# A change to a kernel

A Trainium2 kernel in Tile for eight cores. Each change is traced through the code before it is run; then its result is given, and at the end why.

## The inputs

From the reference program:

~~~python
D_MODEL = 1024
BATCH = 1
SEQ = 2048
DEPTH = 1
CTX_LEN = 256
GRID_W = 64
EPS = 1e-6
NEG_INF = -1e30
GDN_HEADS = 4
GDN_DK = 128
GDN_DV = 128
GDN_QKV = GDN_HEADS * (2 * GDN_DK + GDN_DV)
GDN_WIDTH = GDN_HEADS * GDN_DV
SHORT_CONV = 5
CHUNK = 64
ATT_HEADS = 8
ATT_KV_HEADS = 2
ATT_GROUP = ATT_HEADS // ATT_KV_HEADS
ATT_HD = 64
ATT_WIDTH = ATT_HEADS * ATT_HD
ATT_KV_WIDTH = ATT_KV_HEADS * ATT_HD
WINDOW = 128
ATT_BLOCK = 128
ROPE_BASE = 10000.0
AXIS_DIM = ATT_HD // 2
STATE_SIZES = (GDN_QKV, 2 * GDN_HEADS, 2 * GDN_HEADS, ATT_KV_WIDTH, ATT_KV_WIDTH)
REST_SIZES = (GDN_WIDTH, ATT_WIDTH, ATT_WIDTH, D_MODEL, D_MODEL)
N_STATE = GDN_QKV + 4 * GDN_HEADS + 2 * ATT_KV_WIDTH
N_IN = N_STATE + GDN_WIDTH + 2 * ATT_WIDTH + 2 * D_MODEL
kernel_name = 'hybrid_gdn_swa_prefix_dit'
_drawn_inputs = setup_float32
def setup_float32(seed: int = 0) -> dict:
    key = jax.random.key(0)
    ks = jax.random.split(key, 18)
    f32 = jnp.float32
    def nrm(k, shape, s):
        return jax.random.normal(k, shape, f32) * s
    x = nrm(ks[0], (BATCH, SEQ, D_MODEL), 1.0)
    c = nrm(ks[1], (BATCH, D_MODEL), 1.0)
    ctx = nrm(ks[2], (BATCH, CTX_LEN, D_MODEL), 1.0)
    c_ctx = nrm(ks[3], (D_MODEL,), 1.0)
    norm_w = 1.0 + nrm(ks[4], (DEPTH, D_MODEL), 0.02)
    w_mod = nrm(ks[5], (DEPTH, D_MODEL, 3 * D_MODEL), 0.5 * D_MODEL ** -0.5)
    b_mod = nrm(ks[6], (DEPTH, 3 * D_MODEL), 0.01)
    w_in = nrm(ks[7], (DEPTH, D_MODEL, N_IN), D_MODEL ** -0.5)
    conv_w = nrm(ks[8], (DEPTH, SHORT_CONV, GDN_QKV), SHORT_CONV ** -0.5)
    a_log = jnp.log(jax.random.uniform(ks[9], (DEPTH, 2, GDN_HEADS), f32, 1.0, 16.0))
    dt = jnp.exp(jax.random.uniform(ks[10], (DEPTH, 2, GDN_HEADS), f32, math.log(1e-3), math.log(1e-1)))
    dt_bias = dt + jnp.log(-jnp.expm1(-dt))
    gdn_norm_w = 1.0 + nrm(ks[11], (DEPTH, GDN_DV), 0.02)
    q_norm_w = 1.0 + nrm(ks[12], (DEPTH, ATT_HD), 0.02)
    k_norm_w = 1.0 + nrm(ks[13], (DEPTH, ATT_HD), 0.02)
    sink = nrm(ks[14], (DEPTH, ATT_HEADS), 0.5)
    w_proj_a = nrm(ks[15], (DEPTH, GDN_WIDTH, D_MODEL), GDN_WIDTH ** -0.5)
    w_proj_b = nrm(ks[16], (DEPTH, ATT_WIDTH, D_MODEL), ATT_WIDTH ** -0.5)
    w_out = nrm(ks[17], (DEPTH, D_MODEL, D_MODEL), D_MODEL ** -0.5)
    return {'x': x, 'c': c, 'ctx': ctx, 'c_ctx': c_ctx, 'norm_w': norm_w, 'w_mod': w_mod,
            'b_mod': b_mod, 'w_in': w_in, 'conv_w': conv_w, 'a_log': a_log, 'dt_bias': dt_bias,
            'gdn_norm_w': gdn_norm_w, 'q_norm_w': q_norm_w, 'k_norm_w': k_norm_w, 'sink': sink,
            'w_proj_a': w_proj_a, 'w_proj_b': w_proj_b, 'w_out': w_out}
def setup_float32(seed=0):
    import zlib
    import numpy as np
    out = dict(_drawn_inputs(seed))
    spreads = {}
    factors = {'ctx': 7.737,
     'c_ctx': 3.769,
     'norm_w': 8.0,
     'b_mod': 8.0,
     'a_log': 3.843,
     'gdn_norm_w': 8.0,
     'q_norm_w': 8.0,
     'k_norm_w': 8.0,
     'sink': 8.0}
    for name, (base, spread) in spreads.items():
        noise = np.random.default_rng([zlib.crc32(name.encode()), seed]).standard_normal(out[name].shape)
        drawn = base * np.exp(spread * noise) if base else spread * noise
        out[name] = jnp.asarray(drawn.astype(out[name].dtype))
    for name, factor in factors.items():
        out[name] = (out[name] * factor).astype(out[name].dtype)
    return out
def setup_inputs():
    return {k: jnp.asarray(v).astype(jnp.bfloat16) for k, v in setup_float32(0).items()}
~~~

## The kernel

This version passes the check below. Parts that the changes do not touch are left out, as marked.

~~~python
import numpy as np
import ml_dtypes
from concourse import mybir
import concourse.bass as bass
from concourse.libnrt import PhysicalAddress, get_dma_mask_from_physical, logical_to_physical_core_id
F32 = mybir.dt.float32
BF = mybir.dt.bfloat16
FP = mybir.dt.float16
U16 = mybir.dt.uint16
ALU = mybir.AluOpType
ACT = mybir.ActivationFunctionType
AX = mybir.AxisListType
GROUPS = [list(range(8))]
NEG = -1.0e30
def input_shard_spec():
    mesh = ("core_a", "core_b", "hbm")
    return {"w_mod": (None, None, mesh), "b_mod": (None, mesh)}
def _tables():
    bf = ml_dtypes.bfloat16
    i = np.arange(128)
    r, c = i[:, None], i[None, :]
    t = {}
    ident = np.eye(128)
    rev = ident[::-1]
    perm = np.stack([ident if p < 4 else rev for p in range(8)]).astype(np.float16)
# ... lines 26 to 56 left out
    for p in range(8):
        for w in range(4):
            lt = p % 4 + 4 - 4 * (w % 2)
            tok = 128 * (lt if p < 4 else 15 - lt) + i
            for ax, pos in ((0, tok // 64), (1, tok % 64)):
# ... lines 62 to 66 left out
                rope[p, :, w, 1, o + 16:o + 32] = np.sin(ang)
    sv = np.zeros((8, 128, 2), np.float32)
    sv[4:, :, 0] = 1.0
    sv[:4, :, 1] = 1.0
    def raw16(a, lead):
        return np.ascontiguousarray(a).view(np.uint16).reshape(a.shape[:lead] + (-1,))
    id8 = np.broadcast_to(ident.astype(np.float16), (8, 128, 128))
    t["a"] = np.concatenate([raw16(perm, 2), raw16(id8, 2), raw16(sv, 2)], 2)
    t["b"] = np.concatenate([raw16(cb, 1), raw16(lvs, 1)], 1)
    t["p"] = np.concatenate([raw16(rope.astype(np.float32), 2), raw16(am, 2)], 2)
    return t
def kernel(tc, ins, outs):
    nc = tc.nc
    out = outs[0]
    tab = {k: nc.inline_tensor(v, name="tab_" + k) for k, v in _tables().items()}
    pid = nc.partition_id()
    s = pid // 4
    h = pid % 4
    x, w_in = ins["x"], ins["w_in"]
    from contextlib import ExitStack
    es = ExitStack()
    P1 = es.enter_context(tc.sbuf_pool(name="p1", bufs=1))
    PX = es.enter_context(tc.sbuf_pool(name="px", bufs=3))
    PS = es.enter_context(tc.psum_pool(name="ps", bufs=1))
    PR = es.enter_context(tc.sbuf_pool(name="pr", bufs=1))
    PY = es.enter_context(tc.sbuf_pool(name="py", bufs=1))
    def ps_a(shape, dt=F32):
        return PS.tile(shape, dt, tag="a", bufs=4, name="psa")
    def ps_b(shape, dt=F32):
        return PS.tile(shape, dt, tag="b", bufs=1, name="psb")
    def ps_d(shape, dt=F32):
        return PS.tile(shape, dt, tag="d", bufs=1, name="psd")
    def ps_s(shape, dt=F32):
        return PS.tile(shape, dt, tag="a", bufs=4, name="pss")
    V, A, T, G, S = nc.vector, nc.scalar, nc.tensor, nc.gpsimd, nc.sync
    cT = P1.tile([128, 2, 8], BF, name="cT")
    S.dma_start(out=cT[:, 0, :], in_=ins["c"][0, :].rearrange("(p k) -> p k", p=128))
    A.dma_start(out=cT[:, 1, :], in_=ins["c_ctx"].rearrange("(p k) -> p k", p=128))
    wmod = PR.tile([128, 8, 384], BF, name="wmod", offset=41792)
    S.dma_start(out=wmod[:], in_=ins["w_mod"][0].rearrange("(p k) n -> p k n", p=128))
    bmod = P1.tile([128, 3], BF, name="bmod")
    A.dma_start(out=bmod[:], in_=ins["b_mod"][0].rearrange("(m p) -> p m", p=128))
    nw = P1.tile([128, 8], BF, name="nw")
    A.dma_start(out=nw[:], in_=ins["norm_w"][0, :].rearrange("(k p) -> p k", p=128))
    ta = P1.tile([128, 260], U16, name="ta")
    S.dma_start(out=ta[:], in_=tab["a"][bass.ds(pid, 1)].rearrange("o p f -> p (o f)"))
    perm, ident = ta[:, 0:128].bitcast(FP), ta[:, 128:256].bitcast(FP)
    sv = ta[:, 256:260].bitcast(F32)
    xw2 = P1.tile([128, 2, 1024], BF, name="xw2")
    nx = [0]
    def load_x(src):
        t = PY.tile([128, 1024], FP, name="xt%d" % nx[0], offset=2048 * (nx[0] % 8))
        nx[0] += 1
        S.dma_start(out=t[:].bitcast(BF), in_=src)
        return t
    xts = {}
    for i in range(2):
        xts["c%d" % i] = load_x(ins["ctx"][0, bass.ds(128 * i + s * (128 - 256 * i), 128), :])
    for i in range(4):
        xts["l%d" % i] = load_x(x[0, bass.ds(128 * i + s * (1920 - 256 * i), 128), :])
    wi = w_in[0].rearrange("(k p) n -> p k n", p=128)
    wq = PR.tile([128, 8, 3, 128], BF, name="wq", offset=33600)
    for m in range(3):
        S.dma_start(out=wq[:, :, m, :], in_=wi[:, :, bass.ds(h * 128 + 512 * m, 128)])
    cw = P1.tile([128, 5, 3], BF, name="cw")
    for m in range(3):
        S.dma_start(out=cw[:, :, m:m + 1],
                    in_=ins["conv_w"][0, :, bass.ds(h * 128 + 512 * m, 128)].rearrange("t (p o) -> p t o", o=1))
    wbd = P1.tile([128, 8, 16], BF, name="wbd")
    S.dma_start(out=wbd[:], in_=wi[:, :, 1536:1552])
    for i in range(4, 6):
        xts["l%d" % i] = load_x(x[0, bass.ds(128 * i + s * (1920 - 256 * i), 128), :])
    tb = P1.tile([128, 1920], U16, name="tb")
    S.dma_start(out=tb[:], in_=tab["b"][:])
    cb = tb[:, 0:1024].bitcast(BF).rearrange("p (a b) -> p a b", a=8)
    Mgt, Mlt, Mle, Mge, ones, identb, NEG1, NEG2 = [cb[:, i, :] for i in range(8)]
    lv = tb[:, 1024:1920].bitcast(FP).rearrange("p (d l c) -> p d l c", d=2, l=7)
    ald = P1.tile([128, 2, 8], BF, name="ald")
    S.dma_start(out=ald[:, 0, :], in_=ins["a_log"].rearrange("o a b -> (o a b)").partition_broadcast(128))
    S.dma_start(out=ald[:, 1, :], in_=ins["dt_bias"].rearrange("o a b -> (o a b)").partition_broadcast(128))
    for j in range(2):
        lt = h + 4 - 4 * j
        S.dma_start(out=xw2[:, j, :], in_=x[0, bass.ds(128 * ((lt + s * (15 - 2 * lt)) % 16), 128), :])
    own = []
    for j in range(2):
        t = PY.tile([128, 1024], FP, name="xt%d" % nx[0], offset=2048 * (nx[0] % 8))
        nx[0] += 1
        own.append((xw2[:, j, :], t[:]))
    for i in range(6, 9):
        xts["l%d" % i] = load_x(x[0, bass.ds(128 * i + s * (1920 - 256 * i), 128), :])
    wza = PR.tile([128, 8, 128], BF, name="wza", offset=39744)
    S.dma_start(out=wza[:], in_=wi[:, :, bass.ds(h * 128 + 1808, 128)])
    gnw = P1.tile([128, 128], BF, name="gnw")
    S.dma_start(out=gnw[:], in_=ins["gdn_norm_w"][0, :].partition_broadcast(128))
    tp = P1.tile([128, 1536], U16, name="tp")
    S.dma_start(out=tp[:], in_=tab["p"][bass.ds(pid, 1)].rearrange("o p f -> p (o f)"))
    rope = tp[:, 0:1024].bitcast(F32).rearrange("p (w t e) -> p w t e", w=4, t=2)
    am = tp[:, 1024:1536].bitcast(BF).rearrange("p (j b c) -> p j b c", j=2, b=2)
    qkw = P1.tile([128, 2, 64], BF, name="qkw")
    S.dma_start(out=qkw[:, 0, :], in_=ins["q_norm_w"][0, :].partition_broadcast(128))
    S.dma_start(out=qkw[:, 1, :], in_=ins["k_norm_w"][0, :].partition_broadcast(128))
    snk = P1.tile([128, 8], BF, name="snk")
    S.dma_start(out=snk[:], in_=ins["sink"][0, :].partition_broadcast(128))
    silc = P1.tile([128, 2, 8], F32, name="silc")
    A.activation(silc[:], cT[:], ACT.Tanh, scale=0.5)
    silb = P1.tile([128, 2, 8], BF, name="silb")
    sil2 = P1.tile([128, 2, 8], F32, name="sil2")
    V.scalar_tensor_tensor(sil2[:], silc[:], 1.0, cT[:], ALU.add, ALU.mult)
    V.tensor_scalar(silb[:], sil2[:], 0.5, None, ALU.mult)
    pm = ps_a([128, 3, 2])
    for m in range(3):
        for k in range(8):
            T.matmul(pm[:, m, :], wmod[:, k, m * 128:(m + 1) * 128], silb[:, :, k], start=(k == 0), stop=(k == 7))
    mine = P1.tile([128, 6], F32, name="mine")
    V.tensor_tensor(mine[:].rearrange("p (m t) -> p m t", t=2), pm[:], bmod[:].unsqueeze(2).to_broadcast([128, 3, 2]), ALU.add)
    mods = P1.tile([128, 8, 6], F32, name="mods")
    with tc.collective(replica_groups=GROUPS, shared_outs=[mods[:]], sems=1) as cc:
        inc = cc.remote_dma_broadcast_einops(mods[:], mine[:], remote_sem=cc.sems[0], repeat="R p f -> S p R f")
        cc.wait_inc(cc.sems[0], inc, acquire=[mods[:]])
    mv = mods[:].rearrange("p r (m t) -> p (r m) t", t=2)
    ssq = P1.tile([128, 16], F32, name="ssq")
    rs = P1.tile([128, 16], F32, name="rs")
    mhalf = P1.tile([128, 16], F32, name="mhalf")
    G.memset(mhalf[:], -0.5)
    def rsqrt(dst, src, eps, e):
        G.tensor_scalar(dst, src, eps, None, ALU.add)
        G.tensor_tensor(dst, dst, e, ALU.pow)
    def norm_group(tiles, j0):
        n = len(tiles)
        for i, (src, dst) in enumerate(tiles):
            col = ssq[:, j0 + i:j0 + i + 1]
            junk = PX.tile([128, 1024], BF, name="junk", tag="w8", bufs=2)
            A.activation(junk[:], src, ACT.Square, scale=1.0 / 32.0, accum_out=col)
        rsqrt(rs[:, j0:j0 + n], ssq[:, j0:j0 + n], 1e-6, mhalf[:, 0:n])
        for i, (src, dst) in enumerate(tiles):
            V.tensor_scalar(dst, src, rs[:, j0 + i:j0 + i + 1], None, ALU.mult)
        return [dst for src, dst in tiles]
    def in_place(*names):
        return [(xts[nm][:].bitcast(BF), xts[nm][:]) for nm in names]
    def ps_c(shape, dt=F32):
        return PS.tile(shape, dt, tag="c", bufs=2, name="psq")
    hT = PR.tile([128, 8, 11, 128], FP, name="hT", offset=0)
    hN = P1.tile([128, 8, 2, 128], FP, name="hN")
    flip = [0]
    def evict_affine(dst, src, k, t):
        flip[0] ^= 1
        if flip[0]:
            A.activation(dst, src, ACT.Identity, scale=scl[:, k, t:t + 1], bias=mv[:, k, t:t + 1])
        else:
            V.tensor_scalar(dst, src, scl[:, k, t:t + 1], mv[:, k, t:t + 1], ALU.mult, ALU.add)
    def transposes(dst, tiles, lo, pmat, t, ps):
        n = len(tiles)
        for k in range(8):
            p = ps([128, n, 128], FP)
            for i in range(n):
                T.transpose(p[:, i, :], tiles[i][:, k * 128:(k + 1) * 128], pmat)
            evict_affine(dst[:, k, lo:lo + n, :], p[:], k, t)
    raw = PR.tile([128, 3, 1028], FP, name="raw", offset=22528)
    rawc = PR.tile([128, 2, 260], FP, name="rawc", offset=28704)
    G.memset(raw[:, :, 0:2], 0.0)
    G.memset(rawc[:, :, 0:2], 0.0)
    G.memset(rawc[:, :, 258:260], 0.0)
    def qkv_group(g, ps):
        for m in (1, 2, 0):
            p = ps([128, 512])
            for k in range(8):
                T.matmul(p[:], wq[:, k, m, :], hT[:, k, 2 + 4 * g:6 + 4 * g, :].rearrange("p a b -> p (a b)"),
                         start=(k == 0), stop=(k == 7))
            A.activation(raw[:, m, 2 + 512 * g:514 + 512 * g], p[:], ACT.Copy)
    dg = PR.tile([128, 5, 3, 128], FP, name="dg", offset=29760)
    def conv_weights():
        wsel = P1.tile([128, 5, 3], F32, name="wsel")
        wtmp = P1.tile([128, 5, 3], F32, name="wtmp")
        for tap in range(5):
            V.tensor_scalar(wtmp[:, tap, :], cw[:, 4 - tap, :], sv[:, 0:1], 0.5, ALU.mult, ALU.mult)
            V.tensor_scalar(wsel[:, tap, :], cw[:, tap, :], sv[:, 1:2], 0.5, ALU.mult, ALU.mult)
        V.tensor_tensor(wsel[:], wsel[:], wtmp[:], ALU.add)
        for tap in range(5):
            for m in range(3):
                V.tensor_scalar(dg[:, tap, m, :], ident, wsel[:, tap, m:m + 1], None, ALU.mult)
    z = P1.tile([128, 10, 3, 128], FP, name="z", tag="z")
    qk = z
    eps2 = P1.tile([128, 2, 5], F32, name="eps2")
    G.memset(eps2[:, 0, :], 128e-6)
    G.memset(eps2[:, 1, :], 1e-6)
    rn = P1.tile([128, 2, 10], F32, name="rn")
    def conv_chunk(c, ps):
        m0 = 1 if c < 2 else 0
        p = ps([128, 3, 128])
        for m in range(m0, 3):
            for tap in range(5):
                src = rawc[:, m - 1, c * 128 + tap:c * 128 + tap + 128] if c < 2 else \
                    raw[:, m, (c - 2) * 128 + tap:(c - 2) * 128 + tap + 128]
                T.matmul(p[:, m, :], src, dg[:, tap, m, :], start=(tap == 0), stop=(tap == 4))
        th = PX.tile([128, 3, 128], F32, name="th", tag="th2", bufs=1)
        A.activation(th[:, m0:3, :], p[:, m0:3, :], ACT.Tanh)
        V.scalar_tensor_tensor(z[:, c, m0:3, :], th[:, m0:3, :], 1.0, p[:, m0:3, :], ALU.add, ALU.mult)
    def l2(c0, c1, m0):
        n = c1 - c0
        for c in range(c0, c1):
            for m in range(m0, 2):
                sq = PX.tile([128, 128], BF, name="sq", bufs=1)
                A.activation(sq[:], z[:, c, m, :], ACT.Square, scale=1.0 if m else 128 ** 0.5, accum_out=rn[:, m, c:c + 1])
        r = rn[:, m0:2, c0:c1]
        G.tensor_tensor(r, r, eps2[:, m0:2, 0:n], ALU.add)
        G.tensor_tensor(r, r, mhalf[:, 0:n * (2 - m0)].rearrange("p (a b) -> p a b", b=n), ALU.pow)
        for m in range(m0, 2):
            V.tensor_tensor(qk[:, c0:c1, m, :], z[:, c0:c1, m, :], rn[:, m, c0:c1].unsqueeze(2).to_broadcast([128, n, 128]), ALU.mult)
    kqT = P1.tile([128, 10, 2, 128], FP, name="kqT", tag="kqT")
    def kq_transposes(c0, c1, m0, ps):
        n = c1 - c0
        p = ps([128, n, 2, 128], FP)
        for i in range(n):
            T.transpose(p[:, i, 0, :], qk[:, c0 + i, 1, :], ident)
            if m0 == 0:
                T.transpose(p[:, i, 1, :], qk[:, c0 + i, 0, :], ident)
        A.activation(kqT[:, c0:c1, 0:2 - m0, :], p[:, :, 0:2 - m0, :], ACT.Copy)
    bd = P1.tile([128, 10, 16], F32, name="bd")
    def bd_proj(c0, c1, ps):
        n = c1 - c0
        p = ps([128, n, 16])
        for i in range(n):
            for k in range(8):
                T.matmul(p[:, i, :], hT[:, k, c0 + i, :], wbd[:, k, :], start=(k == 0), stop=(k == 7))
        V.tensor_copy(bd[:, c0:c1, :], p[:])
    beta8 = P1.tile([128, 10, 8], F32, name="beta8")
    ea = P1.tile([128, 8], F32, name="ea")
    dec = P1.tile([128, 10, 8], F32, name="dec")
    sp = P1.tile([128, 10, 8], F32, name="sp")
    spb = P1.tile([128, 10, 8], F32, name="spb")
    g8 = P1.tile([128, 10, 8], F32, name="g8")
    bt = P1.tile([128, 2, 10], F32, name="bt")
    lnb = P1.tile([128, 2, 10], F32, name="lnb")
    gg = P1.tile([128, 2, 10], BF, name="gg")
    ggf = P1.tile([128, 2, 10], F32, name="ggf")
    eg = P1.tile([128, 3, 2, 10], F32, name="eg")
    egb = P1.tile([128, 2, 10], F32, name="egb")
    negE = P1.tile([128, 2, 10], F32, name="negE")
    def gate_math(c0, c1, ps):
        n = c1 - c0
        A.activation(beta8[:, c0:c1, :], bd[:, c0:c1, 0:8], ACT.Tanh, scale=0.5)
        V.tensor_scalar(beta8[:, c0:c1, :], beta8[:, c0:c1, :], 0.5, 0.5, ALU.mult, ALU.add)
        V.tensor_tensor(dec[:, c0:c1, :], bd[:, c0:c1, 8:16], ald[:, 1:2, :].to_broadcast([128, n, 8]), ALU.add)
        A.activation(sp[:, c0:c1, :], dec[:, c0:c1, :], ACT.Softplus)
        A.activation(spb[:, c0:c1, :], bd[:, c0:c1, 0:8], ACT.Softplus, scale=-1.0)
        V.tensor_tensor(g8[:, c0:c1, :], sp[:, c0:c1, :], ea[:].unsqueeze(1).to_broadcast([128, n, 8]), ALU.mult)
        for d in range(2):
            col = h + 4 * s if d == 0 else h + 4 - 4 * s
            V.tensor_copy(bt[:, d, c0:c1].unsqueeze(2), beta8[:, c0:c1, bass.ds(col, 1)])
            V.tensor_scalar(lnb[:, d, c0:c1].unsqueeze(2), spb[:, c0:c1, bass.ds(col, 1)], -1.0, None, ALU.mult)
            V.tensor_copy(gg[:, d, c0:c1].unsqueeze(2), g8[:, c0:c1, bass.ds(col, 1)])
        V.tensor_copy(ggf[:, :, c0:c1], gg[:, :, c0:c1])
        p = ps([128, 3, 2, n])
        mats = [[Mle, Mgt, ones], [Mge, Mlt, ones]]
        for q in range(3):
            for d in range(2):
                T.matmul(p[:, q, d, :], mats[d][q], gg[:, d, c0:c1], start=True, stop=True)
        A.activation(eg[:, :, :, c0:c1], p[:], ACT.Exp)
        V.tensor_scalar(negE[:, :, c0:c1], eg[:, 0, :, c0:c1], -1.0, None, ALU.mult)
        V.tensor_tensor(egb[:, :, c0:c1], eg[:, 1, :, c0:c1], bt[:, :, c0:c1], ALU.mult)
    def raw_transposes(dst, tiles, lo, pmat, ps):
        n = len(tiles)
        for k in range(8):
            p = ps([128, n, 128], FP)
            for i in range(n):
                T.transpose(p[:, i, :], tiles[i][:, k * 128:(k + 1) * 128], pmat)
            V.tensor_copy(dst[:, k, lo:lo + n, :], p[:])
    def modulate(dst, lo, n, t):
        for k in range(8):
            evict_affine(dst[:, k, lo:lo + n, :], dst[:, k, lo:lo + n, :], k, t)
    ctx_t = norm_group(in_place("c0", "c1"), 0)
    raw_transposes(hT, ctx_t, 0, perm, ps_a)
    first = norm_group(in_place("l0", "l1", "l2", "l3"), 2)
    scl = P1.tile([128, 8, 2], F32, name="scl")
    V.scalar_tensor_tensor(scl[:], mv[:, 8:16, :], 1.0, nw[:].unsqueeze(2).to_broadcast([128, 8, 2]), ALU.add, ALU.mult)
    modulate(hT, 0, 2, 1)
    transposes(hT, first, 2, perm, 0, ps_a)
    conv_weights()
    for m in range(2):
        p = ps_a([128, 256])
        for k in range(8):
            T.matmul(p[:], wq[:, k, 1 + m, :], hT[:, k, 0:2, :].rearrange("p a b -> p (a b)"), start=(k == 0), stop=(k == 7))
        A.activation(rawc[:, m, 2:258], p[:], ACT.Copy)
    A.activation(ea[:], ald[:, 0, :], ACT.Exp)
    V.tensor_scalar(ea[:], ea[:], -1.0, None, ALU.mult)
    offd = P1.tile([128, 128], FP, name="offd")
    V.tensor_scalar(offd[:], ident, -1.0, 1.0, ALU.mult, ALU.add)
    ZL = [P1.tile([128, 7, 5, 128], FP, name="ZL%d" % i, tag="ZL%d" % i) for i in range(2)]
    for d in range(2):
        for l in range(7):
            (V, G)[d].tensor_copy(ZL[d][:, l, :, :], ident.unsqueeze(1).to_broadcast([128, 5, 128]))
    half2 = norm_group(in_place("l4", "l5", "l6", "l7", "l8"), 6)
    own_t = norm_group(own, 11)
    qkv_group(0, ps_a)
    transposes(hT, half2[0:4], 6, perm, 0, ps_c)
    transposes(hT, half2[4:5], 10, perm, 0, ps_c)
    transposes(hN, own_t, 0, ident, 0, ps_b)
    conv_chunk(0, ps_a)
    conv_chunk(1, ps_a)
    for c in range(2, 5):
        conv_chunk(c, ps_a)
    bd_proj(0, 10, ps_a)
    l2(0, 2, 1)
    l2(2, 5, 0)
    gate_math(0, 10, ps_a)
    kq_transposes(0, 2, 1, ps_a)
    kq_transposes(2, 5, 0, ps_a)
    tasks = [(0, c) for c in range(10)] + [(1, c) for c in range(9, 1, -1)]
    NT = len(tasks)
    Rs = [P1.tile([128, n, 4, 128], FP, name="R%d" % i, tag="R%d" % i) for i, n in enumerate((10, 8))]
    def Rt(t):
        return Rs[t // 10][:, t % 10, :, :]
    class Lane:
        def __init__(self, ts):
            self.ts, self.d = ts, tasks[ts[0]][0]
            d, n = self.d, len(ts)
            self.n = n
            self.AW = PX.tile([128, 5, 3, 128], FP, name="AW%d" % d, tag="AW%d" % d, bufs=1)
            self.Um, self.kn, self.kd = [
                PX.tile([128, 5, 128], FP, name=nm + str(d), bufs=1) for nm in ("Um", "kn", "kd")]
            self.AT, self.Tm, self.PT = [self.AW[:, :, i, :] for i in range(3)]
        def decay(self):
            d, n, ts = self.d, self.n, self.ts
            c0 = tasks[ts[0]][1]
            gl = PX.tile([128, 5, 128], BF, name="gl", bufs=2)
            V.tensor_tensor(gl[:, 0:n, :], (Mgt, Mlt)[d].unsqueeze(1).to_broadcast([128, n, 128]),
                            ggf[:, d, c0:c0 + n].unsqueeze(2).to_broadcast([128, n, 128]), ALU.mult)
            G.tensor_copy(self.Tm[:, 0:n, :], ident.unsqueeze(1).to_broadcast([128, n, 128]))
            G.tensor_copy(self.Um[:, 0:n, :], ident.unsqueeze(1).to_broadcast([128, n, 128]))
            self.Dm = PX.tile([128, 5, 128], FP, name="Dm", tag="Dm", bufs=2)
            for b0 in range(0, n, 4):
                m = min(4, n - b0)
                p = ps_a([128, m, 128])
                for i in range(m):
                    T.matmul(p[:, i, :], gl[:, b0 + i, :], (Mle, Mge)[d], start=True, stop=False)
                    T.matmul(p[:, i, :], identb, (NEG1, NEG2)[d], start=False, stop=True)
                for i in range(m):
                    c = c0 + b0 + i
                    A.activation(self.Dm[:, b0 + i, :], p[:, i, :], ACT.Exp, bias=lnb[:, d, c:c + 1])
        def products(self, kk, cmin):
            n, c0 = self.n, tasks[self.ts[0]][1]
            for lo, hi, w in ((c0, min(2, c0 + n), 1), (max(2, c0), c0 + n, 2)):
                if lo < hi:
                    V.tensor_tensor(self.AW[:, lo - c0:hi - c0, 0:2 * w - 1:2, :], kk[:, lo - cmin:hi - cmin, 0:w, :],
                                    self.Dm[:, lo - c0:hi - c0, :].unsqueeze(2).to_broadcast([128, hi - lo, w, 128]), ALU.mult)
            dst = self.AT[:, 0:n, :]
            V.tensor_tensor(dst, dst, ident.unsqueeze(1).to_broadcast([128, n, 128]), ALU.add)
        def scaled(self):
            d, n = self.d, self.n
            c0 = tasks[self.ts[0]][1]
            for dst, by in ((self.kn, negE), (self.kd, egb)):
                G.tensor_tensor(dst[:, 0:n, :], qk[:, c0:c0 + n, 1, :], by[:, d, c0:c0 + n].unsqueeze(2).to_broadcast([128, n, 128]), ALU.mult)
        def level(self, l):
            d, n = self.d, self.n
            AT, Tm, Um, Z = self.AT, self.Tm, self.Um, ZL[self.d]
            b = 1 << l
            def first(ap):
                return ap.rearrange("p n (a w b) -> p n a w b", w=2, b=b)[:, :, :, d, :]
            def second(ap):
                return ap.rearrange("p n (a w b) -> p n a w b", w=2, b=b)[:, :, :, 1 - d, :]
            def h4(ap):
                return ap.rearrange("p n (a b) -> p n a b", b=b)
# ... lines 429 to 460 left out
        def maps(self):
# ... lines 462 to 473 left out
            for i, t in enumerate(ts):
# ... lines 475 to 479 left out
                if c >= 2:
                    qd = PX.tile([128, 128], FP, name="qd", bufs=2)
# ... lines 482 to 491 left out
    def both(lanes, l):
        gens = [ln.level(l) for ln in lanes]
        for _ in range(2):
            for g in gens:
                next(g)
    def setup(*lanes):
        cmin = min(tasks[t][1] for ln in lanes for t in ln.ts)
        kk = PX.tile([128, 5, 2, 128], FP, name="kk", bufs=1)
# ... lines 500 to 512 left out
    def run(*lanes):
        setup(*lanes)
        for l in range(7):
            both(lanes, l)
        for ln in lanes:
            ln.maps()
# ... lines 519 to 527 left out
    zs = PR.tile([128, 8, 128], FP, name="zs", offset=33600)
    thz = PR.tile([128, 8, 128], FP, name="thz", offset=30720)
    for c0 in (0, 4):
# ... lines 531 to 539 left out
    for lo, hi in ((5, 7), (7, 10)):
# ... lines 541 to 544 left out
    qks = P1.tile([128, 2, 64], F32, name="qks")
# ... lines 546 to 548 left out
    for lo, hi, r in ((0, 2, 1), (2, 4, 0)):
# ... lines 550 to 552 left out
    def weights(src, nm):
        w = PX.tile([128, 8, src.shape[2]], BF, name=nm, tag="w8", bufs=2)
        S.dma_start(out=w[:], in_=src)
        return w
    wgs = {}
    wkv = PR.tile([128, 8, 256], BF, name="wkv", offset=41792)
    S.dma_start(out=wkv[:], in_=wi[:, :, 1552:1808])
# ... lines 560 to 565 left out
    krs = P1.tile([128, 16], F32, name="krs")
    qrs = P1.tile([128, 16], F32, name="qrs")
    vv = P1.tile([128, 8, 2, 65], BF, name="vv")
    G.memset(vv[:, :, :, 64:65], 1.0)
    kr = PX.tile([128, 4, 128], F32, name="kr", tag="y1", bufs=1)
    kmine = P1.tile([128, 2, 384], BF, name="kmine")
# ... lines 572 to 583 left out
    qr = PY.tile([128, 2, 512], F32, name="qr", offset=0)
# ... lines 585 to 589 left out
    def norm_rope(E, src, n, nr, nt, g, rstd, w0, wrow, pool2, off, nm):
        t1 = PR.tile([128, n, 64], F32, name="t1" + nm, offset=22528)
        t2 = PR.tile([128, nr, 64], F32, name="t2" + nm, offset=26624)
# ... lines 593 to 607 left out
        dst = pool2.tile([128, 64 * n], FP, name=nm + "rt", **off)
# ... lines 609 to 611 left out
    kT = P1.tile([128, 2, 8, 128], FP, name="kT")
    qT = P1.tile([128, 2, 8, 128], FP, name="qT")
# ... lines 614 to 624 left out
    kall = PY.tile([128, 16, 384], BF, name="kall", offset=4096)
    with tc.collective(replica_groups=GROUPS, shared_outs=[kall[:]], sems=1, alternate_barrier_sems=True) as cc:
        inc = cc.remote_dma_broadcast_einops(kall[:].rearrange("p (r j) f -> p r (j f)", j=2), kmine[:].rearrange("p j f -> p (j f)"),
                                             remote_sem=cc.sems[0], repeat="R p f -> S p R f")
        cc.wait_inc(cc.sems[0], inc, acquire=[kall[:]])
    q = (h + 5) // 8
    for w, rank, j in ((0, 4 * s + (h + 3) % 4, 1 - (h + 3) // 4), (2, (pid + 1 + 3 * q) % 8, 0),
                       (3, 4 * s + (h + 3) % 4, 1), (5, 4 * s + (h + 1) % 4, 1 - (h + 1) // 4)):
        src = kall[:, bass.ds(2 * rank + j, 1), :].rearrange("p o f -> p (o f)")
        G.tensor_copy(kT[0:64, :, w, :], src[0:64, 0:256].bitcast(FP).rearrange("p (g e) -> p g e", g=2))
        G.tensor_copy(vv[:, w, :, 0:64], src[:, 256:384].rearrange("p (g e) -> p g e", g=2))
    o1 = PR.tile([128, 8, 128], FP, name="o1", offset=35648)
    def scan_step(t, S_prev, dst=None):
# ... lines 638 to 644 left out
        Sn = PX.tile([128, 128], BF, name="Sn", bufs=4)
# ... lines 646 to 666 left out
    smine = P1.tile([128, 128], BF, name="smine")
    s0 = P1.tile([128, 128], BF, name="s0")
    last = V.tensor_copy(smine[:], st)
    with tc.collective(replica_groups=GROUPS, shared_outs=[s0[:]], sems=1, alternate_barrier_sems=True) as cc:
        for arm in tc.SwitchCoreId([mybir.EngineType.Pool]):
# ... lines 672 to 676 left out
            cc.remote_dma(s0[:], smine[:], remote_sem=cc.sems[0], pid=to.pnc, routing_id=to.rid, dma_engine_mask=mask)
            cc.wait_inc(cc.sems[0], bin(back).count("1"), acquire=[s0[:]])
    lb.maps()
    wpa = P1.tile([128, 4, 1024], BF, name="wpa", tag="ZL0")
    S.dma_start(out=wpa[:], in_=ins["w_proj_a"][0].rearrange("(k p) n -> p k n", p=128))
    wo = []
    for i in range(2):
        w = P1.tile([128, 4, 1024], BF, name="wo%d" % i, tag=("R0", "ZL1")[i])
        S.dma_start(out=w[:], in_=ins["w_out"][0, 512 * i:512 * i + 512].rearrange("(k p) n -> p k n", p=128))
        wo.append(w)
    yall = [P1.tile([128, 8, 128], BF, name="yall0", tag="z"), PX.tile([128, 8, 128], BF, name="yall1", tag="AW0", bufs=1)]
    oss = P1.tile([128, 8], F32, name="oss")
    st = s0[:]
    for g in range(2):
        osum = PX.tile([128, 4, 128], F32, name="osum", tag="jk", bufs=1)
# ... lines 692 to 695 left out
        junk = PX.tile([128, 128], BF, name="junko", bufs=1)
        lo = 4 - 4 * g
# ... lines 698 to 700 left out
        ya = PX.tile([128, 4, 128], FP, name="ya", bufs=1)
        V.tensor_tensor(osum[:], osum[:], oss[:, lo:lo + 4].unsqueeze(2).to_broadcast([128, 4, 128]), ALU.mult)
        V.tensor_tensor(ya[:], osum[:], zs[:, lo:lo + 4, :], ALU.mult)
        yaT = PR.tile([128, 2, 4, 128], BF, name="yaT%d" % g, offset=37696 + 2048 * g)
# ... lines 705 to 709 left out
        with tc.collective(replica_groups=GROUPS, shared_outs=[yall[g][:]], sems=1, alternate_barrier_sems=True) as cc:
            inc = cc.remote_dma_broadcast_einops(yall[g][:], yaT[:].rearrange("p a b f -> p (a b) f"), remote_sem=cc.sems[0],
                                                 rearrange="R p s f -> s p R f")
            cc.wait_inc(cc.sems[0], inc, acquire=[yall[g][:]])
    for j in range(2):
        p = ps_c([64, 8, 128], FP)
# ... lines 716 to 718 left out
    ybT = P1.tile([128, 4, 256], BF, name="ybT")
    nmx = P1.tile([128, 2, 8], F32, name="nmx")
    mx5 = P1.tile([128, 2, 5, 8], F32, name="mx5")
    nm2 = P1.tile([128, 2, 8, 33], FP, name="nm2")
    esx = P1.tile([128, 2, 8], F32, name="esx")
    G.memset(nm2[:], 0.0)
    def scores(j, kv):
        for b in range(5):
            p = ps_c([128, 4, 128])
            for e in range(4):
                T.matmul(p[:, e, :], qT[:, j, 4 * kv + e, :], kT[:, kv, (6, 7, 3 * j + 1, 3 * j, 3 * j + 2)[b], :], start=True, stop=(b < 3))
                if b >= 3:
                    T.matmul(p[:, e, :], identb, am[:, j, b - 3, :], start=False, stop=True)
            V.tensor_reduce(mx5[:, j, b, 4 * kv:4 * kv + 4], p[:], AX.X, ALU.max)
# ... lines 733 to 746 left out
    def values(j, kv):
        if kv == 0:
            ybs[j] = PX.tile([128, 8, 64], F32, name="yb", tag="y1", bufs=1)
            recs[j] = PX.tile([128, 8], F32, name="rec", bufs=2)
        if kv == 0:
            pT = PX.tile([128, 5, 4, 128], FP, name="pT", bufs=1)
        else:
            pT = PY.tile([128, 5, 4, 128], FP, name="pU", offset=8192)
        order = [6, 7, 3 * j + 1, 3 * j, 3 * j + 2]
        for b in range(5):
            p = ps_c([128, 4, 128])
            T.matmul(p[:], kT[:, kv, order[b], :], qT[:, j, 4 * kv:4 * kv + 4, :], start=True, stop=(b < 3))
            if b >= 3:
                T.matmul(p[:], am[:, j, b - 3, :], identb.unsqueeze(1).to_broadcast([128, 4, 128]), start=False, stop=True)
            A.activation(pT[:, b, :, :], p[:], ACT.Exp)
        po = ps_b([128, 4, 65])
# ... lines 763 to 765 left out
        r4 = recs[j][:, 4 * kv:4 * kv + 4].unsqueeze(2)
        V.tensor_tensor(r4, po[:, :, 64:65], esx[:, j, 4 * kv:4 * kv + 4].unsqueeze(2), ALU.add)
        V.reciprocal(r4, r4)
        V.tensor_tensor(ybs[j][:, 4 * kv:4 * kv + 4, :], po[:, :, 0:64], r4.to_broadcast([128, 4, 64]), ALU.mult)
    def finish(j):
        yb = ybs[j]
        ybb = PX.tile([128, 512], FP, name="ybb", tag="ybb", bufs=1)
        V.scalar_tensor_tensor(ybb[:], yb[:].rearrange("p a b -> p (a b)"), 0.5, zbs[:, j, :], ALU.mult, ALU.mult)
        p = ps_d([128, 4, 128], FP)
        for b in range(4):
            T.transpose(p[:, b, :], ybb[:, b * 128:(b + 1) * 128], ident)
        A.activation(ybT[:, :, j * 128:(j + 1) * 128], p[:], ACT.Copy)
        for m in (0, 4):
            p = (ps_b if m else ps_d)([128, 4, 128])
            for e in range(4):
                for k in range(4):
                    T.matmul(p[:, e, :], wpb[:, k, (m + e) * 128:(m + e + 1) * 128], ybT[:, k, 128 * j:128 * j + 128], start=(k == 0), stop=(k == 3))
            V.scalar_tensor_tensor(yb2[:, j, m:m + 4, :], tgs[1][:, m:m + 4, 128 * j:128 * j + 128], 1.0, p[:], ALU.add, ALU.mult)
    scores(0, 0)
    scores(0, 1)
# ... lines 786 to 789 left out
    tgs = [PR.tile([128, 8, 256], FP, name="tg%d" % i, offset=41792 + 4096 * i) for i in range(2)]
    def gate(gi):
        wg = wgs[gi]
        for m in range(2):
            p = ps_d([128, 2, 256])
            for e in range(2):
                for k in range(8):
                    T.matmul(p[:, e, :], wg[:, k, (2 * m + e) * 128:(2 * m + e + 1) * 128],
                             hN[:, k, :, :].rearrange("p a b -> p (a b)"), start=(k == 0), stop=(k == 7))
            e0 = 4 * (gi % 2) + 2 * m
            A.activation(tgs[gi // 2][:, e0:e0 + 2, :], p[:], ACT.Tanh, scale=0.5)
    for gi in (2, 3, 0, 1):
        gate(gi)
    zbs = P1.tile([128, 2, 512], FP, name="zbs")
    for j in range(2):
# ... lines 805 to 807 left out
        th = PX.tile([128, 512], F32, name="thzb", tag="th2", bufs=1)
        A.activation(th[:], p[:], ACT.Tanh, scale=0.5)
        V.scalar_tensor_tensor(zbs[:, j, :], th[:], 1.0, p[:], ALU.add, ALU.mult)
    gbc = P1.tile([128, 8, 128], BF, name="gbc")
    ghi = P1.tile([128, 8], F32, name="ghi")
    V.tensor_scalar(ghi[:], mv[:, 16:24, 0], 0.5, None, ALU.mult)
    for q in range(2):
        p = ps_b([128, 4, 128])
        gdg = PX.tile([128, 5, 128], BF, name="gdg", tag="Dm", bufs=2)
        for k in range(4):
            V.tensor_scalar(gdg[:, k, :], identb, ghi[:, 4 * q + k:4 * q + k + 1], None, ALU.mult)
        T.matmul(p[:], ones, gdg[:, 0:4, :], start=True, stop=True)
        A.activation(gbc[:, 4 * q:4 * q + 4, :], p[:], ACT.Copy)
    wpb = PX.tile([128, 4, 1024], BF, name="wpb", tag="w8", bufs=2)
    S.dma_start(out=wpb[:], in_=ins["w_proj_b"][0].rearrange("(k p) n -> p k n", p=128))
    yb2 = PY.tile([128, 2, 8, 128], FP, name="yb2", offset=4096)
    values(0, 0)
    values(0, 1)
    finish(0)
    values(1, 0)
    values(1, 1)
    yT = P1.tile([128, 2, 8, 128], BF, name="yT", tag="kqT")
    omine = PY.tile([128, 2, 1024], BF, name="omine", offset=0)
    every = [PR.tile([128, 8, 1024], BF, name="every0", offset=0)]
    every += [PR.tile([128, 8, 512], BF, name="every%d" % (1 + q), offset=16384 + 8192 * q) for q in range(2)]
    for ev in every:
        for r in range(8):
            z0 = G.memset(ev[:, r, :].bitcast(F32), 0.0)
            tc.add_manual_dep(z0.ins, last.ins.name, mybir.DependencyInfo(mybir.DependencyClass.Sync, mybir.DependencyReason.DATA))
    ov = out[0].rearrange("(t p) d -> p t d", p=128)
    def send(i, src, t0, o):
        ev, n = every[i], src.shape[1]
        for arm in tc.SwitchCoreId([mybir.EngineType.Pool]):
            rank = arm.logical % 8
            phys = [logical_to_physical_core_id(arm.logical - rank + r, arm.node_id_4, trn_type="TRN2") for r in range(8)]
            to = PhysicalAddress.from_phys(phys[0])
            masks = [get_dma_mask_from_physical(c, phys[0]) for c in phys]
            cc.remote_dma(ev[:, rank, :], src, remote_sem=cc.sems[i], pid=to.pnc, routing_id=to.rid,
                          dma_engine_mask=masks[rank])
            if rank == 0:
                cc.wait_inc(cc.sems[i], sum(bin(m).count("1") for m in masks), acquire=[ev[:]])
        S.dma_start(out=ov[:, t0:t0 + 4, o:o + n], in_=ev[:, 0:4, :])
        for r in range(4, 8):
            S.dma_start(out=ov[:, 19 - t0 - r, o:o + n], in_=ev[:, r, :])
    with tc.collective(replica_groups=GROUPS, shared_outs=[ev[:] for ev in every], sems=3, alternate_barrier_sems=True) as cc:
        for j in range(2):
            if j:
                finish(1)
            for m in range(0, 8, 4):
                p = ps_a([128, 4, 128])
                for e in range(4):
                    for k in range(4):
                        T.matmul(p[:, e, :], wpa[:, k, (m + e) * 128:(m + e + 1) * 128],
                                 yall[j][:, bass.ds(4 * s + k, 1), :].rearrange("p o f -> p (o f)"), start=(k == 0), stop=(k == 3))
                y1 = PX.tile([128, 4, 128], F32, name="y1", tag="th2", bufs=1)
                V.scalar_tensor_tensor(y1[:], tgs[0][:, m:m + 4, 128 * j:128 * j + 128], 1.0, p[:], ALU.add, ALU.mult)
                V.tensor_tensor(yT[:, j, m:m + 4, :], y1[:], yb2[:, j, m:m + 4, :], ALU.add)
            for q in range(2):
                p = ps_a([128, 512])
                for k in range(8):
                    T.matmul(p[:], yT[:, j, k, :], wo[k // 4][:, k % 4, q * 512:(q + 1) * 512], start=(k == 0), stop=(k == 7))
                og = PX.tile([128, 512], F32, name="og", tag="jk", bufs=1)
                V.tensor_tensor(og[:], p[:], gbc[:, 4 * q:4 * q + 4, :].rearrange("p a b -> p (a b)"), ALU.mult)
                V.tensor_tensor(omine[:, j, q * 512:(q + 1) * 512], og[:], xw2[:, j, q * 512:(q + 1) * 512], ALU.add)
                if j:
                    send(1 + q, omine[:, 1, q * 512:(q + 1) * 512], 0, q * 512)
            if not j:
                send(0, omine[:, 0, :], 4, 0)
    es.close()
~~~

## The check

Each version is built for the chip and then run in the instruction-level simulator with its race detector on. The run must end, and the outputs must be finite and agree with the reference within bounds. A version can fail by a data race, a semaphore race, a deadlock, NaN or inf, wrong values, a read of memory that it has not written, or a refusal by the build. The simulator fills memory that was never written with NaN and refuses most reads of bytes that still belong to an earlier tile. Tile gives a tile its slot at its first write; tiles of one tag take their slots in the order in which the code first writes them, while other ready work may be reordered; a deadlock over slots is found when the kernel is built. The race detector takes semaphore waits and drains, with what follows from them, as order. Queue order serves between TensorE's matmuls and transposes, except in the row-tile case below; on another engine it does not order a compute instruction's write after an earlier compute instruction's read, whatever the distance. It also counts as data races, when nothing orders them, two engines on one PSUM bank and 32-partition quadrant, reads included; two matmuls from different row tiles of one tiling mode into one bank and quadrant; and two Pool instructions in which different Q7 cores both read or both write the same 16 partitions, the cores being counted from each operand's start partition. A wait on an engine's compute instruction covers its earlier compute instructions. Most reads of SBUF or PSUM bytes last written under another tensor's name are refused, padding included.

## Change 1, to the kernel above

~~~diff
--- before.py
+++ after.py
@@ -137,10 +137,13 @@
     for i in range(4, 6):
         xts["l%d" % i] = load_x(x[0, bass.ds(128 * i + s * (1920 - 256 * i), 128), :])
     tb = P1.tile([128, 1920], U16, name="tb")
-    S.dma_start(out=tb[:], in_=tab["b"][:])
     cb = tb[:, 0:1024].bitcast(BF).rearrange("p (a b) -> p a b", a=8)
     Mgt, Mlt, Mle, Mge, ones, identb, NEG1, NEG2 = [cb[:, i, :] for i in range(8)]
     lv = tb[:, 1024:1920].bitcast(FP).rearrange("p (d l c) -> p d l c", d=2, l=7)
+    xr = P1.tile([128, 3, 1024], FP, name="xr", tag="R1")
+    for i in range(6, 9):
+        xts["l%d" % i] = xr[:, i - 6, :]
+        S.dma_start(out=xr[:, i - 6, :].bitcast(BF), in_=x[0, bass.ds(128 * i + s * (1920 - 256 * i), 128), :])
     ald = P1.tile([128, 2, 8], BF, name="ald")
     S.dma_start(out=ald[:, 0, :], in_=ins["a_log"].rearrange("o a b -> (o a b)").partition_broadcast(128))
     S.dma_start(out=ald[:, 1, :], in_=ins["dt_bias"].rearrange("o a b -> (o a b)").partition_broadcast(128))
@@ -152,8 +155,7 @@
         t = PY.tile([128, 1024], FP, name="xt%d" % nx[0], offset=2048 * (nx[0] % 8))
         nx[0] += 1
         own.append((xw2[:, j, :], t[:]))
-    for i in range(6, 9):
-        xts["l%d" % i] = load_x(x[0, bass.ds(128 * i + s * (1920 - 256 * i), 128), :])
+    S.dma_start(out=tb[:], in_=tab["b"][:])
     wza = PR.tile([128, 8, 128], BF, name="wza", offset=39744)
     S.dma_start(out=wza[:], in_=wi[:, :, bass.ds(h * 128 + 1808, 128)])
     gnw = P1.tile([128, 128], BF, name="gnw")
@@ -189,8 +191,7 @@
     mhalf = P1.tile([128, 16], F32, name="mhalf")
     G.memset(mhalf[:], -0.5)
     def rsqrt(dst, src, eps, e):
-        G.tensor_scalar(dst, src, eps, None, ALU.add)
-        G.tensor_tensor(dst, dst, e, ALU.pow)
+        G.tensor_scalar(dst, src, eps, -0.5, ALU.add, ALU.pow)
     def norm_group(tiles, j0):
         n = len(tiles)
         for i, (src, dst) in enumerate(tiles):
@@ -238,17 +239,14 @@
         wsel = P1.tile([128, 5, 3], F32, name="wsel")
         wtmp = P1.tile([128, 5, 3], F32, name="wtmp")
         for tap in range(5):
-            V.tensor_scalar(wtmp[:, tap, :], cw[:, 4 - tap, :], sv[:, 0:1], 0.5, ALU.mult, ALU.mult)
-            V.tensor_scalar(wsel[:, tap, :], cw[:, tap, :], sv[:, 1:2], 0.5, ALU.mult, ALU.mult)
-        V.tensor_tensor(wsel[:], wsel[:], wtmp[:], ALU.add)
+            G.tensor_scalar(wtmp[:, tap, :], cw[:, 4 - tap, :], sv[:, 0:1], 0.5, ALU.mult, ALU.mult)
+            G.tensor_scalar(wsel[:, tap, :], cw[:, tap, :], sv[:, 1:2], 0.5, ALU.mult, ALU.mult)
+        G.tensor_tensor(wsel[:], wsel[:], wtmp[:], ALU.add)
         for tap in range(5):
             for m in range(3):
-                V.tensor_scalar(dg[:, tap, m, :], ident, wsel[:, tap, m:m + 1], None, ALU.mult)
+                G.tensor_scalar(dg[:, tap, m, :], ident, wsel[:, tap, m:m + 1], None, ALU.mult)
     z = P1.tile([128, 10, 3, 128], FP, name="z", tag="z")
     qk = z
-    eps2 = P1.tile([128, 2, 5], F32, name="eps2")
-    G.memset(eps2[:, 0, :], 128e-6)
-    G.memset(eps2[:, 1, :], 1e-6)
     rn = P1.tile([128, 2, 10], F32, name="rn")
     def conv_chunk(c, ps):
         m0 = 1 if c < 2 else 0
@@ -267,9 +265,8 @@
             for m in range(m0, 2):
                 sq = PX.tile([128, 128], BF, name="sq", bufs=1)
                 A.activation(sq[:], z[:, c, m, :], ACT.Square, scale=1.0 if m else 128 ** 0.5, accum_out=rn[:, m, c:c + 1])
-        r = rn[:, m0:2, c0:c1]
-        G.tensor_tensor(r, r, eps2[:, m0:2, 0:n], ALU.add)
-        G.tensor_tensor(r, r, mhalf[:, 0:n * (2 - m0)].rearrange("p (a b) -> p a b", b=n), ALU.pow)
+        for m in range(m0, 2):
+            rsqrt(rn[:, m, c0:c1], rn[:, m, c0:c1], 1e-6 if m else 128e-6, mhalf[:, 0:n])
         for m in range(m0, 2):
             V.tensor_tensor(qk[:, c0:c1, m, :], z[:, c0:c1, m, :], rn[:, m, c0:c1].unsqueeze(2).to_broadcast([128, n, 128]), ALU.mult)
     kqT = P1.tile([128, 10, 2, 128], FP, name="kqT", tag="kqT")
@@ -324,23 +321,11 @@
         A.activation(eg[:, :, :, c0:c1], p[:], ACT.Exp)
         V.tensor_scalar(negE[:, :, c0:c1], eg[:, 0, :, c0:c1], -1.0, None, ALU.mult)
         V.tensor_tensor(egb[:, :, c0:c1], eg[:, 1, :, c0:c1], bt[:, :, c0:c1], ALU.mult)
-    def raw_transposes(dst, tiles, lo, pmat, ps):
-        n = len(tiles)
-        for k in range(8):
-            p = ps([128, n, 128], FP)
-            for i in range(n):
-                T.transpose(p[:, i, :], tiles[i][:, k * 128:(k + 1) * 128], pmat)
-            V.tensor_copy(dst[:, k, lo:lo + n, :], p[:])
-    def modulate(dst, lo, n, t):
-        for k in range(8):
-            evict_affine(dst[:, k, lo:lo + n, :], dst[:, k, lo:lo + n, :], k, t)
     ctx_t = norm_group(in_place("c0", "c1"), 0)
-    raw_transposes(hT, ctx_t, 0, perm, ps_a)
-    first = norm_group(in_place("l0", "l1", "l2", "l3"), 2)
     scl = P1.tile([128, 8, 2], F32, name="scl")
     V.scalar_tensor_tensor(scl[:], mv[:, 8:16, :], 1.0, nw[:].unsqueeze(2).to_broadcast([128, 8, 2]), ALU.add, ALU.mult)
-    modulate(hT, 0, 2, 1)
-    transposes(hT, first, 2, perm, 0, ps_a)
+    transposes(hT, ctx_t, 0, perm, 1, ps_a)
+    transposes(hT, norm_group(in_place("l0", "l1", "l2", "l3"), 2), 2, perm, 0, ps_a)
     conv_weights()
     for m in range(2):
         p = ps_a([128, 256])
@@ -829,27 +814,30 @@
     yT = P1.tile([128, 2, 8, 128], BF, name="yT", tag="kqT")
     omine = PY.tile([128, 2, 1024], BF, name="omine", offset=0)
     every = [PR.tile([128, 8, 1024], BF, name="every0", offset=0)]
-    every += [PR.tile([128, 8, 512], BF, name="every%d" % (1 + q), offset=16384 + 8192 * q) for q in range(2)]
+    pieces = [(0, 512), (512, 256), (768, 256)]
+    every += [PR.tile([128, 8, n], BF, name="every%d" % (1 + i), offset=16384 + 16 * o) for i, (o, n) in enumerate(pieces)]
     for ev in every:
         for r in range(8):
             z0 = G.memset(ev[:, r, :].bitcast(F32), 0.0)
             tc.add_manual_dep(z0.ins, last.ins.name, mybir.DependencyInfo(mybir.DependencyClass.Sync, mybir.DependencyReason.DATA))
     ov = out[0].rearrange("(t p) d -> p t d", p=128)
-    def send(i, src, t0, o):
+    def send(i, src, o):
         ev, n = every[i], src.shape[1]
         for arm in tc.SwitchCoreId([mybir.EngineType.Pool]):
             rank = arm.logical % 8
             phys = [logical_to_physical_core_id(arm.logical - rank + r, arm.node_id_4, trn_type="TRN2") for r in range(8)]
             to = PhysicalAddress.from_phys(phys[0])
             masks = [get_dma_mask_from_physical(c, phys[0]) for c in phys]
-            cc.remote_dma(ev[:, rank, :], src, remote_sem=cc.sems[i], pid=to.pnc, routing_id=to.rid,
+            cc.remote_dma(ev[:, rank if rank < 4 else 11 - rank, :], src, remote_sem=cc.sems[i], pid=to.pnc, routing_id=to.rid,
                           dma_engine_mask=masks[rank])
             if rank == 0:
                 cc.wait_inc(cc.sems[i], sum(bin(m).count("1") for m in masks), acquire=[ev[:]])
-        S.dma_start(out=ov[:, t0:t0 + 4, o:o + n], in_=ev[:, 0:4, :])
-        for r in range(4, 8):
-            S.dma_start(out=ov[:, 19 - t0 - r, o:o + n], in_=ev[:, r, :])
-    with tc.collective(replica_groups=GROUPS, shared_outs=[ev[:] for ev in every], sems=3, alternate_barrier_sems=True) as cc:
+        if i == 0:
+            S.dma_start(out=ov[:, 4:12, :], in_=ev[:])
+        else:
+            S.dma_start(out=ov[:, 0:4, o:o + n], in_=ev[:, 0:4, :])
+            A.dma_start(out=ov[:, 12:16, o:o + n], in_=ev[:, 4:8, :])
+    with tc.collective(replica_groups=GROUPS, shared_outs=[ev[:] for ev in every], sems=4, alternate_barrier_sems=True) as cc:
         for j in range(2):
             if j:
                 finish(1)
@@ -862,15 +850,15 @@
                 y1 = PX.tile([128, 4, 128], F32, name="y1", tag="th2", bufs=1)
                 V.scalar_tensor_tensor(y1[:], tgs[0][:, m:m + 4, 128 * j:128 * j + 128], 1.0, p[:], ALU.add, ALU.mult)
                 V.tensor_tensor(yT[:, j, m:m + 4, :], y1[:], yb2[:, j, m:m + 4, :], ALU.add)
-            for q in range(2):
-                p = ps_a([128, 512])
+            for i, (o, n) in enumerate(pieces if j else [(0, 512), (512, 512)]):
+                p = ps_a([128, n])
                 for k in range(8):
-                    T.matmul(p[:], yT[:, j, k, :], wo[k // 4][:, k % 4, q * 512:(q + 1) * 512], start=(k == 0), stop=(k == 7))
+                    T.matmul(p[:], yT[:, j, k, :], wo[k // 4][:, k % 4, o:o + n], start=(k == 0), stop=(k == 7))
                 og = PX.tile([128, 512], F32, name="og", tag="jk", bufs=1)
-                V.tensor_tensor(og[:], p[:], gbc[:, 4 * q:4 * q + 4, :].rearrange("p a b -> p (a b)"), ALU.mult)
-                V.tensor_tensor(omine[:, j, q * 512:(q + 1) * 512], og[:], xw2[:, j, q * 512:(q + 1) * 512], ALU.add)
+                V.tensor_tensor(og[:, 0:n], p[:], gbc[:].rearrange("p a b -> p (a b)")[:, o:o + n], ALU.mult)
+                V.tensor_tensor(omine[:, j, o:o + n], og[:, 0:n], xw2[:, j, o:o + n], ALU.add)
                 if j:
-                    send(1 + q, omine[:, 1, q * 512:(q + 1) * 512], 0, q * 512)
+                    send(1 + i, omine[:, 1, o:o + n], o)
             if not j:
-                send(0, omine[:, 0, :], 4, 0)
+                send(0, omine[:, 0, :], 0)
     es.close()
~~~

### Trace

1. Hunks in the diff's order.
 - Loads: the `tb` load moves after the `xw2` loads. `l6`..`l8` go into a new tile `xr` [128,3,1024] FP, tag "R1", instead of PY tiles at rotating offsets.
 - `rsqrt`: two Pool instructions become one `tensor_scalar` with add, then pow.
 - `conv_weights`: moves from V to G, buffers `wtmp`, `wsel`, `dg`.
 - `eps2` and its memsets go; `l2` calls `rsqrt` per `m`.
 - `raw_transposes` and `modulate` go; context tiles go through `transposes(..., 1, ps_a)`, after `scl`.
 - Tail: `every` becomes four tiles, `send` permutes slots and merges stores, one store moves to the ACT queue, sems go from 3 to 4, and j=1 runs three pieces.

2. `xr` slot. Size is 3*1024*2 = 6144 bytes; R1 is 8*4*128*2 = 8192. The tag takes the larger, so no growth. First writes: `xr` by the three S DMAs at the start, R1 much later by `maps` for tasks 10 to 17. Could R1's first write wait on an `xr` accessor that itself waits on R1? Accessors of `xr` are the DMAs, `A.activation(junk[:], src, ACT.Square...)`, the in-place `V.tensor_scalar`, and the transposes of `half2[0:4]` (l6, l7) and `half2[4:5]` (l8). None uses R data. No cycle.

3. Is `xts["l6"]` usable in `in_place`? It is now the view `xr[:, 0, :]`, shape [128,1024]; `[:]` and `.bitcast(BF)` apply to views elsewhere (`ta[:, 0:128].bitcast(FP)`). Rows 0, 1, 2 match l6, l7, l8. Each row is written in full (1024 bf16) before Square reads it. The in-place normalise keeps element addresses, as it did for the PY tiles.

4. PY numbering. `nx` now gives c0,c1 = 0,1; l0..l3 = 2..5; l4,l5 = 6,7; own = 8,9, offsets 0 and 2048, as before. Own tiles replace c0,c1 after the context transposes, which come earlier in the code, so the slot wait is met. Offsets 4096, 6144 and 8192 now have one loader fewer each; nothing printed reads an xt10..xt12.

5. `tb` readers: `gate_math` (`Mle`, `ones`), `decay`, and later lines. Only views are made before the load; the DMA is issued in code before all the readers. Closed.

6. `rsqrt`: `G.tensor_scalar(dst, src, eps, -0.5, ALU.add, ALU.pow)` gives (src+eps)^-0.5, the same as before. Is pow legal here on Pool? The passing kernel runs pow on Pool as `G.tensor_tensor(dst, dst, e, ALU.pow)`, and runs Pool `tensor_scalar` with add; the combination is new. The Trainium skill does not say whether pow is allowed in this form. Operands are SBUF fp32, scalars are fp32 immediates. No refusal follows from a printed line, so this remains an open risk. `e` is unused, but `mhalf[:, 0:n]` still slices legally: n is at most 5 in the printed calls.

7. `l2`: for m=0, eps 128e-6; for m=1, 1e-6, equal to the removed `eps2` rows. `l2(0, 2, 1)` runs m=1 only, so unwritten `rn[:, 0, 0:2]` is not read. `l2(2, 5, 0)` reads columns 2..4 for both m, each written by `accum_out`. No printed reader of `eps2` is left.

8. `conv_weights` on G. `sv[:, 0:1]` is fp32 [128,1]; `cw` bf16 in, `wtmp` fp32 out; `dg` fp16 from fp16 `ident` with an fp32 scalar. All are SBUF, so the Trainium skill's PSUM page, which forbids GpSimd any PSUM operand, is not touched. The Pool chain wtmp -> wsel -> add -> dg all starts at partition 0, so each Q7 core keeps its own 16 partitions, and Tile tracks the dependencies besides. T reads `dg` in `conv_chunk` after a tracked wait. `wsel` is filled for all five taps before the add.

9. Context path. `evict_affine(dst, p, k, 1)` reads `scl[:, k, 1:2]` and `mv[:, k, 1:2]`; `scl` is now written before it. The value is the same affine on the same transpose, with one fp16 rounding less. PSUM tiles are tag "a", four slots, each evicted by A or V. Could waiting for `mods` cycle? `mods` needs `mine`, `pm`, `silb`; `pm` is the first tag "a" tile and its reader precedes everything here. No cycle.

10. `every` layout in bytes: every0 0..16384; every1 at 16384, 8*512*2 = 8192, to 24576; every2 at 16384+16*512 = 24576, 4096, to 28672; every3 at 16384+16*768 = 28672, to 32768. No overlap, the same end as before, below `zs` at 33600. Memsets view 256 bf16 as 128 fp32 and cover all eight rows of each tile, so the stores on ranks other than 0 read written zeros.

11. Row mapping. Slot is `rank if rank < 4 else 11 - rank`: 4->7, 5->6, 6->5, 7->4. Core blocks for j=0: h+4 when s=0, 11-h when s=1. Rank 4 owns block 11, slot 7, stored at 4+7 = 11. Rank 7 owns 8, slot 4, stored at 8. Rank 2 owns 6, slot 2, stored at 6. For j=1, rank 4 owns 15: slot 7 is the fourth of `ev[:, 4:8, :]`, landing at 15. Rank 7: slot 4, block 12. The first half goes to 0..3. All 16 blocks are covered once.

12. Pieces. j=0: (0,512),(512,512), then `send(0, omine[:, 0, :], 0)`, n=1024, all of every0. j=1: i=0 (0,512) to every1; i=1 (512,256) to every2; i=2 (768,256) to every3. Source [128,256] matches `ev[:, slot, :]`. Last trip: `wo[1][:, 3, 768:1024]`, `gbc` flat 768:1024, `xw2[:, 1, 768:1024]`; all in bounds. PSUM tile [128,256] fp32 is 1024 bytes, one bank. `og[:, 0:n]` is written and read with the same n.

13. Semaphores: indices 0..3 with `sems=4`; each takes one round of eight senders, and rank 0 waits for the sum of mask bits. Could different increments meet one wait? Within this collective each sem has only its own piece's senders, so no two pieces' increments meet one wait.

14. Stores. S reads `ev[:, 0:4, :]` and A reads `ev[:, 4:8, :]`; both follow `wait_inc(... acquire=[ev[:]])`, a tracked access. They write disjoint blocks 0..3 and 12..15. Rank 0's A queue blocks at that store, yet `finish(1)`, holding the last printed A compute, is earlier. Columns 0:512, 512:768, 768:1024 are disjoint.

15. Weighing. No certain fault appears. The remaining risk is the build's view of pow in a Pool `tensor_scalar`, then hidden users of the removed names. The riskiest new access is `xr` under tag "R1", closed by the `half2` transposes, its last readers, standing before any R1 write. The forecast is a pass.

Verdict before the run: it passes the check (chance of passing: 77 in 100).

### Result

The version was refused by the build.

~~~text
AssertionError: tensor_scalar on nc.gpsimd: op0=add and op1=pow must each be one of bypass, add, subtract, mult, max, min, is_equal, is_gt, is_ge, is_le, is_lt, the Pool engine's TENSOR_SCALAR op set (neuron-cc: NCC_IXCG966 "Instruction engine check failed (Pool)"; a bit-vector op pair is a Vector-engine-only form there, NCC_IBIR766). not_equal and the bit-vector ops run on nc.vector.tensor_scalar; divide, pow, mod and abs_max on neither engine's tensor_scalar
~~~

## Trying a fix

Step 6 left this point open. The message names a `tensor_scalar` on `nc.gpsimd` with op0=add and op1=pow; add is in the Pool op set it lists and pow is not. The change fused the two lines of `rsqrt` into `G.tensor_scalar(dst, src, eps, -0.5, ALU.add, ALU.pow)`, which the first `norm_group` call builds. The message allows pow on neither engine's `tensor_scalar`, so moving the line to V would not help. A repair has to supply the power through another instruction form: the passing kernel ran `G.tensor_tensor` with `ALU.pow` against `mhalf`. Both changed callers, `norm_group` and `l2`, still pass that exponent as `e`, so mending the helper cures both. The other new Pool `tensor_scalar` lines, in `conv_weights`, use only mult.

~~~diff
--- before.py
+++ after.py
@@ -192,5 +192,6 @@
     G.memset(mhalf[:], -0.5)
     def rsqrt(dst, src, eps, e):
-        G.tensor_scalar(dst, src, eps, -0.5, ALU.add, ALU.pow)
+        G.tensor_scalar(dst, src, eps, None, ALU.add)
+        G.tensor_tensor(dst, dst, e, ALU.pow)
     def norm_group(tiles, j0):
         n = len(tiles)
~~~

Add alone is in the Pool set, and `tensor_tensor` with pow ran in the passing kernel. The exponent slices of `mhalf` match `n`, at most 5 of 16 columns in the printed calls, and every operand starts at partition 0, so each Q7 core keeps its partitions. No space is added. What this early refusal may have hidden is the Pool `conv_weights` with its pointer scalars, `xr` under tag "R1", and the four-piece tail; none shows a fault, so a pass is likely. Chance of passing: 85 in 100.

The patched version passed the check.

The run confirms that the restored `tensor_scalar` and `tensor_tensor` pair is accepted and that nothing else in the change fails the check; the patched version was not run on a chip. The patch cures the fault for the check. It gives up only the fusion inside `rsqrt`. "Both changed callers" is wrong: the change edits `l2` and leaves `norm_group` as it was. No other printed line needs mending.

## Why change 1 failed

The set of allowed ops belongs to the instruction form on its engine, not to the engine alone. Here the build's own engine check holds that rule, and operands, shapes and memories play no part in it. Before the change these lines were protected because the power was a two-tensor operation, with its exponent read from `mhalf`, filled with -0.5.

On a chip. The build refuses this version, so no program exists and nothing reaches a chip.

The trace in hindsight. Step 6 went wrong. It quoted the deciding line, saw that "the combination is new", and named the doubt, but then left it as "an open risk" because no printed line refused it. It weighed pow's legality on Pool from `G.tensor_tensor(dst, dst, e, ALU.pow)`, a different instruction with its own set of ops. Step 15 repeated the doubt and still forecast a pass. Step 9 has a side error that did not decide the result: the old path had no extra fp16 rounding, because `raw_transposes` copied an fp16 PSUM tile into the fp16 `hT`, which loses nothing.

The printed code gave a strong hint before the run, though not the rule itself. The old `rsqrt` spent a second instruction and a whole tile, `G.memset(mhalf[:], -0.5)`, to hold a constant exponent. `l2` did the same with `mhalf`. Code that pays for a constant tensor where an immediate would do suggests that the immediate form is not available.

The tail, which steps 10 to 14 examined, also stands in the patched version, which passed.

To carry over. When a change fuses two instructions into one `tensor_scalar`, or moves a `tensor_scalar` to another engine, check each ALU op against the set that this instruction allows on that engine. The same op in a `tensor_tensor` on the engine is no evidence, and by the message `tensor_scalar` takes pow neither on Pool nor on Vector.
